# A change to a kernel

A Trainium2 kernel in raw Bass. Each change is traced through the code before it is run; then its result is given, and at the end why.

## The inputs

From the reference program:

~~~python
D_MODEL = 1024
BATCH = 1
SEQ = 256
DEPTH = 2
HEAD_DIM = 64
ROPE_THETA = 500000.0
ROT_DIM = HEAD_DIM // 4
GRID_W = 64
EPS = 1e-6
NEG_INF = -1e30
QBLK = 128
A_HEADS = 3 * D_MODEL // (4 * HEAD_DIM)
A_WIDTH = A_HEADS * HEAD_DIM
A_PATTERNS = ((128, 1), (512, 4), (2048, 16))
B_GROUP_DIM = 64
B_GROUPS = D_MODEL // (4 * B_GROUP_DIM)
B_WIDTH = B_GROUPS * B_GROUP_DIM
B_CHUNK = 128
EVEN_IN = 3 * A_WIDTH + 2 * B_WIDTH
C_HEADS = D_MODEL // (2 * HEAD_DIM)
C_Q_RANK = D_MODEL // 4
C_KV_RANK = D_MODEL // 8
C_NOPE = HEAD_DIM
C_ROPE = HEAD_DIM // 2
C_V = HEAD_DIM
D_HEADS = D_MODEL // (2 * HEAD_DIM)
D_KV_HEADS = 2
D_GROUP = D_HEADS // D_KV_HEADS
D_THETA = 10000.0
ODD_IN = C_Q_RANK + C_KV_RANK + C_ROPE + (D_HEADS + 2 * D_KV_HEADS) * HEAD_DIM
N_EXPERTS = 16
EC_FACTOR = 2
EXPERT_FF = 512
N_Q_HEADS = 8
N_KV_HEADS = 2
GROUP = N_Q_HEADS // N_KV_HEADS
WINDOW = 128
ATTN_BLOCK = WINDOW
Q_WIDTH = N_Q_HEADS * HEAD_DIM
KV_WIDTH = N_KV_HEADS * HEAD_DIM
def setup_inputs(seed=0):
    out = dict(first_inputs(seed))
    for name, value in second_inputs(seed + 1).items():
        if name != "x":
            out[name + "_2"] = value
    return out
def setup_inputs(seed=0):
    import zlib
    import numpy as np
    out = dict(_drawn_inputs(seed))
    spreads = {}
    factors = {'even_gmlp_norm': 2.966,
     'even_b_spatial': 2.881,
     'odd_cq_norm': 8.0,
     'odd_ckv_norm': 8.0,
     'odd_dq_norm': 8.0,
     'odd_dk_norm': 8.0,
     'norm_ffn1_2': 4.677,
     'norm_mix_2': 3.495,
     'norm_ffn2_2': 5.541,
     'attn_sinks_2': 18.126,
     'conv_ln_g_2': 22.343,
     'conv_ln_b_2': 23.126,
     'gate_a_b_2': 51.319,
     'gate_x_b_2': 33.801,
     'norm_final_2': 22.141,
     'conv_b_b_2': 8.0,
     'lru_conv_b_2': 4.944,
     'rel_bias_2': 3.226}
    for name, (base, spread) in spreads.items():
        noise = np.random.default_rng([zlib.crc32(name.encode()), seed]).standard_normal(out[name].shape)
        drawn = base * np.exp(spread * noise) if base else spread * noise
        out[name] = jnp.asarray(drawn.astype(out[name].dtype))
    for name, factor in factors.items():
        out[name] = (out[name] * factor).astype(out[name].dtype)
    return out
~~~

## The kernel

This version passes the check below. Parts that the changes do not touch are left out, as marked.

~~~python
from contextlib import ExitStack
import concourse.bass as bass
import numpy as np
from concourse import mybir
F32 = mybir.dt.float32
F32R = mybir.dt.float32r
ACT = mybir.ActivationFunctionType
ALU = mybir.AluOpType
AX = mybir.AxisListType
P = 128
T = 256
NT = T // P
D = 1024
KD = D // P
SLOT = 4096
RING = 6
EPS, LN_EPS = 1e-6, 1e-5
OFF = -1e30
E, CAP = 16, 32
GRP = P // CAP
FF = 2816
# ... lines 22 to 25 left out
HD = 64
A_HEADS, C_HEADS, G_HEADS, S_HEADS = 12, 8, 8, 8
C_DIM = 96
KW = 31
# ... lines 30 to 33 left out
START, N_SLOTS = {}, 0
for _name, _n in STAGES:
# ... lines 36 to 42 stand in the diff
def columns(parts):
    at, out = 0, {}
# ... lines 45 to 48 left out
PCOL, NPARAM = columns(PARAMS)
CCOL, NCONST = columns(CONSTS)
SPAN = 512
def build(nc, stream, params, consts, buckets, final_rows, x_in, out):
    ctx = ExitStack()
    with ctx:
        def sb(name, shape, dt=F32):
            return ctx.enter_context(nc.sbuf_tensor(name, shape, dt))
        def sem(name):
            return ctx.enter_context(nc.semaphore(name))
# ... lines 59 to 65 left out
        cat = sb("cat", [P, NT, D])
# ... lines 67 to 70 left out
        stat = sb("stat", [P, 256])
        ones = sb("ones", [E, T])
        bank = [ctx.enter_context(nc.psum_tensor(f"bank{i}", [P, 512], F32)) for i in range(8)]
        spread = nc.dram_tensor("spread", [8, SPAN], F32)
        def pc(name):
            return par[:, PCOL[name][0]:PCOL[name][1]]
        def cc(name):
            return con[:, CCOL[name][0]:CCOL[name][1]]
        ident, flip = cc("ident"), cc("flip")
        gains = pc("gains").rearrange("p (n k) -> p n k", k=KD)
        W = work
        def region(at, shape):
            n = int(np.prod(shape))
            ap = W[:, at:at + n]
            if len(shape) == 2:
                return ap.rearrange("p (a b) -> p a b", a=shape[0])
            if len(shape) == 3:
                return ap.rearrange("p (a b c) -> p a b c", a=shape[0], b=shape[1])
            return ap
        def part(name, base, at, shape):
            return nc.alloc_sbuf_tensor_at(name, [P] + shape, F32R, offset=base + 4 * at)
        hT_hi = part("hT_hi", hT_base, 0, [KD, T])
        norm_lo, cat_lo = part("norm_lo", cat_base, 0, [KD, T]), part("cat_lo", xn_base, 0, [KD, T])
        act_hi, act_lo = part("act_hi", work_base, 3072, [2, T]), part("act_lo", work_base, 3584, [2, T])
# ... lines 95 to 102 stand in the diff
        slot_in = [sem(f"slot_in{i}") for i in range(RING)]
        slot_used = [sem(f"slot_used{i}") for i in range(RING)]
# ... lines 105 to 111 left out
        turned = sem("turned")
        turn_out = [sem("turn_out_act"), sem("turn_out_dve")]
        turn_src = sem("turn_src")
# ... lines 115 to 120 left out
        scores_done = sem("scores_done")
        masked_done = sem("masked_done")
        probs_done = sem("probs_done")
# ... lines 124 to 130 stand in the diff
        expert_silu = sem("expert_silu")
        expert_act = sem("expert_act")
# ... lines 133 to 154 left out
        bias_out = sem("bias_out")
# ... lines 156 to 165 left out
        rec_hi, rec_lo = sem("rec_hi"), sem("rec_lo")
        final_in = sem("final_in")
        stored = sem("stored")
        def ge(eng, s, v):
            if v > 0:
                eng.wait_ge(s, v)
        def slot(n):
            return ring[:, n % RING, :]
        def loaded(eng, n):
            eng.wait_ge(slot_in[n % RING], 16 * (n // RING + 1))
        def used(eng, n):
            eng.wait_ge(slot_used[n % RING], n // RING + 1)
# ... lines 178 to 180 left out
        def step(eng, ins):
            ins.then_inc(dve_step, 1)
            dve_steps[0] += 1
            eng.wait_ge(dve_step, dve_steps[0])
        def norm_groups(q):
            groups = []
            for b in range(4):
                pieces = [(xn[:, t, (2 * b + kk) * P:(2 * b + kk + 1) * P], kk * T + t * P, P, P)
                          for kk in range(2) for t in range(NT)]
                outs = [(hT[:, 2 * b + kk, :], (P, kk * T, T), gains[:, q, 2 * b + kk:2 * b + kk + 1])
# ... lines 191 to 199 stand in the diff
            return groups
        def pair_groups(blocks):
            groups = []
# ... lines 203 to 209 left out
        uA = region(0, (NT, FF))
        qkA = region(5632, (12, T))
        A_GROUPS = pair_groups([(lambda t, b=b: uA[:, t, b * P:(b + 1) * P], P, qkA[:, b, :]) for b in range(12)])
# ... lines 213 to 223 left out
        C1_GROUPS = [
            ([(uC[:, t, k * P:(k + 1) * P], k * T + t * P, P, P) for k in range(2) for t in range(NT)],
             [(cT[:, k, :], (P, k * T, T), cg[:, k:k + 1]) for k in range(2)]),
            ([(uC[:, t, 256:384], t * P, P, P) for t in range(NT)], [(cT[:, 2, :], (P, 0, T), cg[:, 2:3])]),
        ]
        C2_GROUPS = pair_groups(
            [(lambda t, h=h: upq[:, t, h * C_DIM:(h + 1) * C_DIM], C_DIM, qcT[0:C_DIM, h, :]) for h in range(C_HEADS)]
            + [(lambda t, h=h: kc[:, t, h, :], C_DIM, kcT[0:C_DIM, h, :]) for h in range(C_HEADS)])
        C3_GROUPS = pair_groups(
            [(lambda t, b=b: uC[:, t, 512 + b * P:640 + b * P], P, dT[:, b, :]) for b in range(4)]
            + [(lambda t, b=b: dkk[:, t, 2 * b:2 * b + 2, :].rearrange("p a b -> p (a b)"), P, dT[:, 4 + b, :])
               for b in range(2)])
# ... lines 236 to 240 left out
        bias_s = region(4728, (S_HEADS, 2 * T))
# ... lines 242 to 246 left out
        S1_GROUPS = pair_groups([(lambda t, b=b: uS[:, t, b * P:(b + 1) * P], P, qkS[:, b, :]) for b in range(4)]
                                + [(lambda t, b=b: dkk[:, t, 2 * b:2 * b + 2, :].rearrange("p a b -> p (a b)"), P,
                                    qkS[:, 4 + b, :]) for b in range(2)])
# ... lines 250 to 272 left out
        top8 = W[0:E, 11296:11304]
        posT = region(11304, (NT, E))
# ... lines 275 to 288 stand in the diff
                signal = turn_lo if name in SPLIT_TURNS else turn_out[g % 2]
                totals[signal.name] = totals.get(signal.name, 0) + 1
                TURN_DONE.append((signal, totals[signal.name]))
        def turn_pe(pe, name, lo=0, hi=None):
            first, end = TURN_AT[name]
            for g in range(first + lo, end if hi is None else first + hi):
                if g >= 4:
                    pe.wait_ge(*TURN_DONE[g - 4])
                for src, at, rows, cols in TURNS[g][0]:
                    last = nc.tensor.transpose(bank[g % 4][0:rows, at:at + cols], src, ident)
                last.then_inc(turned, 1)
        def turn_evac(eng, which, name):
            for g in range(*TURN_AT[name]):
                if g % 2 != which:
                    continue
                eng.wait_ge(turned, g + 1)
                for dst, (rows, at, n), gain in TURNS[g][1]:
                    src = bank[g % 4][0:rows, at:at + n]
                    if which == 0:
                        last = nc.scalar.activation(dst, src, ACT.Copy, scale=1.0 if gain is None else gain)
                    elif gain is None:
                        last = nc.vector.tensor_copy(dst, src)
# ... lines 311 to 318 stand in the diff
                eng.wait_ge(turn_hi, TURN_DONE[g][1])
            low = cat_lo if name.startswith("cat") else norm_lo
            for kk in range(2):
                k = 2 * j + kk
                src, high = bank[g % 4][:, kk * T:(kk + 1) * T], hT_hi[:, k, :]
                gain = None if name.startswith("cat") else gains[:, int(name[1:]), k:k + 1]
                if which == 0:
                    last = nc.scalar.activation(high, src, ACT.Copy, scale=1.0 if gain is None else gain)
                elif gain is None:
                    last = nc.vector.tensor_tensor(low[:, k, :], src, high.bitcast(F32), ALU.subtract)
                else:
                    last = nc.vector.scalar_tensor_tensor(low[:, k, :], src, gain, high.bitcast(F32), ALU.mult,
                                                          ALU.subtract)
            last.then_inc(turn_lo if which else turn_hi, 1)
        def turns_out(eng, name):
            first, end = TURN_AT[name]
            for g in range(max(first, end - 2), end):
                eng.wait_ge(*TURN_DONE[g])
# ... lines 337 to 362 left out
        def split_high(act, name, u, it=0):
# ... lines 364 to 368 left out
            nc.scalar.activation(high_buf(name, u), raw_unit(name, u), ACT.Copy).then_inc(hi_done, 1)
# ... lines 370 to 377 left out
        def low_ready(pe, name, u, it=0):
            n = START[name] + u // 4
            if slot_end(name, u):
                pe.wait_ge(slot_used[n % RING], n // RING + 1 + it)
            else:
# ... lines 383 to 388 stand in the diff
        def up(n, tiles, first, base, stride, width, last):
            return (n, tiles, lambda k: slot(n)[:, base + k * stride:base + k * stride + width],
                    lambda k, t: cT[:, first + k, t * P:(t + 1) * P], width, last)
# ... lines 392 to 408 left out
        def split_stage(m):
            for name in SPLIT_PROJ:
                first, end = PROJ_AT[name]
# ... lines 412 to 420 left out
        def proj_pe(pe, name):
            for m in range(*PROJ_AT[name]):
                n, tiles, rhs, lhs, width, last_use = PROJ[m]
                loaded(pe, n)
                for t in range(NT):
# ... lines 426 to 432 left out
                    else:
# ... lines 434 to 440 stand in the diff
                for t in range(NT):
                    if m >= 2:
                        ge(pe, proj_free[t], freed(m - 2, t))
                if m in LAST_ADDS and name in TAILS:
                    for t in range(NT):
                        for j in range(4):
# ... lines 447 to 451 left out
                            for kk in range(2):
                                for left, right in ((hT_hi, high), (left_lo, high), (hT_hi, low)):
                                    mm = nc.tensor.matmul(proj_bank(m, t)[:, 0:width],
# ... lines 455 to 457 left out
                                                          skip_group_check=True)
# ... lines 459 to 462 left out
                    continue
                for j in range(4):
                    u = 4 * (m - first) + j
# ... lines 466 to 472 stand in the diff
                            for left in (hT_hi, left_lo):
                                nc.tensor.matmul(proj_bank(m, t)[:, 0:width], left[:, 2 * j + kk, t * P:(t + 1) * P],
                                                 high[:, kk, 0:width], start=(j == 0 and kk == 0 and left is hT_hi),
                                                 stop=False, skip_group_check=True)
                    low_ready(pe, name, u)
                    for kk in range(2):
                        for t in range(NT):
                            mm = nc.tensor.matmul(proj_bank(m, t)[:, 0:width], hT_hi[:, 2 * j + kk, t * P:(t + 1) * P],
                                                  low[:, kk, 0:width], start=False, stop=(j == 3 and kk == 1),
                                                  skip_group_check=True)
                    mm.then_inc(unit_used, 1)
        def split_proj(eng, which, name, dst=None, midway=None):
            first, end = PROJ_AT[name]
            part_of = split_low if which else split_high
# ... lines 487 to 493 stand in the diff
                if m + 1 < end:
# ... lines 495 to 498 left out
        def proj_out(eng, m, t):
            if split_stage(m):
                name, c = split_stage(m)
                eng.wait_ge(unit_used, UNIT_BASE[name] + 4 * c + 4)
            elif t == 1 and PROJ[m][5]:
                used(eng, PROJ[m][0])
            else:
                eng.wait_ge(proj_done[t], sum(1 for i in range(m + 1)
                                              if not (t == 1 and PROJ[i][5]) and split_stage(i) is None))
        def proj_copy_one(eng, m, t, dst):
            proj_out(eng, m, t)
            src = proj_bank(m, t)[:, 0:PROJ[m][4]]
            if t == 0:
                nc.scalar.activation(dst, src, ACT.Copy).then_inc(proj_free[t], 1)
            else:
                nc.vector.tensor_copy(dst, src).then_inc(proj_free[t], 1)
        def proj_copy(eng, name, t, dst):
            first, end = PROJ_AT[name]
            for m in range(first, end):
                proj_copy_one(eng, m, t, dst(m - first))
        def projected(eng, name):
            m = PROJ_AT[name][1] - 1
            eng.wait_ge(proj_free[0], freed(m, 0))
            eng.wait_ge(proj_free[1], freed(m, 1))
        def residual_add(v, name):
            first, end = PROJ_AT[name]
            for m in range(first, end):
                for t in range(NT):
                    early = m == end - 1 and t == 0 and name in TAILS
                    if early:
                        v.wait_ge(tail_done, TAILS.index(name) + 1)
# ... lines 530 to 543 left out
        SS, MS, RS = 64, 66, 68
        STAGE_AFTER = {"n2": "c_in", "n4": "ffn0", "n6": "ffn1", "n7": "ffn2", "n9": "ffn3"}
        EARLY = 2
        def norm_act(act, p, name=None):
# ... lines 548 to 554 left out
            if name is not None:
                act.wait_ge(power_out, POWERS[name] + 1)
                nc.scalar.activation(xn[:, 0, :], x[:, 0, :], ACT.Copy, scale=stat[:, RS:RS + 1]).then_inc(xn_done[0], 1)
# ... lines 558 to 561 left out
        def norm_root(v, p, name):
# ... lines 563 to 566 left out
            nc.vector.tensor_scalar(stat[:, MS:MS + 2], stat[:, SS:SS + 2], 1.0 / D, EPS, ALU.mult,
                                    ALU.add).then_inc(power_in, 1)
# ... lines 569 to 593 left out
            return slice(64 * (h % 2), 64 * (h % 2) + 64)
# ... lines 595 to 700 stand in the diff
                h, r = view.shape[1], view.shape[2]
                a, b = region(at, (h, r)), region(at + h * r, (h, r))
# ... lines 703 to 721 left out
        def a_mix_dve(v):
# ... lines 723 to 729 left out
            v.wait_ge(turn_src, 1)
# ... lines 731 to 734 left out
            nc.vector.tensor_scalar(stat[:, 80:88], stat[:, 80:88], 1.0 / HD, EPS, ALU.mult,
                                    ALU.add).then_inc(power_in, 1)
# ... lines 737 to 746 left out
            for g in range(4):
                mixed = bank[0][:, :].rearrange("p (t c) -> p t c", t=NT)[:, :, g * HD:(g + 1) * HD]
                last = nc.vector.scalar_tensor_tensor(cat[:, :, 768 + g * HD:768 + (g + 1) * HD], mixed,
# ... lines 750 to 756 stand in the diff
            split_proj(act, 0, "a_in", lambda c: uA[:, 0, c * 512:c * 512 + PROJ[PROJ_AT["a_in"][0] + c][4]])
            projected(act, "a_in")
# ... lines 759 to 765 stand in the diff
            pe.wait_ge(params_in, 16)
            pe.wait_ge(turn_src, 1)
# ... lines 768 to 771 left out
            for t in range(NT):
                for g in range(4):
# ... lines 774 to 783 stand in the diff
        def c_mix_dve(v):
# ... lines 785 to 791 left out
            nc.vector.tensor_scalar(stat[:, 82:84], stat[:, 82:84], 1.0 / 128, EPS, ALU.mult,
                                    ALU.add).then_inc(power_in, 1)
# ... lines 794 to 799 left out
            last.then_inc(turn_src, 1)
            v.wait_ge(turn_src, 3)
# ... lines 802 to 805 left out
            nc.vector.tensor_scalar(stat[:, 84:104], stat[:, 84:104], 1.0 / HD, EPS, ALU.mult,
                                    ALU.add).then_inc(power_in, 1)
            turn_evac(v, 1, "c1")
            v.wait_ge(power_out, POWERS["heads"] + 1)
# ... lines 810 to 821 left out
            last.then_inc(turn_src, 1)
# ... lines 823 to 834 left out
            last.then_inc(turn_src, 1)
# ... lines 836 to 849 left out
        def c_mix_pe(pe):
            split_proj_pe(pe, "c_in")
            pe.wait_ge(turn_src, 3)
# ... lines 853 to 856 left out
            pe.wait_ge(turn_src, 4)
            turn_pe(pe, "c3")
            pe.wait_ge(turn_src, 5)
# ... lines 860 to 867 stand in the diff
        def moe_pe(pe, l, n0):
# ... lines 869 to 1081 left out
        FFN_TURNS = {"ffn0": "n4", "ffn1": "n6", "ffn2": "n7", "ffn3": "n9"}
# ... lines 1083 to 1164 left out
        def ffn_dve(v, i):
# ... lines 1166 to 1189 left out
            for t in range(NT):
                if t == 0:
                    v.wait_ge(tail_done, TAILS.index(name) + 1)
# ... lines 1193 to 1200 left out
        def s_mix_pe(pe):
            n0 = START["s_in"]
            pe.wait_ge(bucket_in, 32)
            nc.tensor.matmul(bank[0][0:8, :], pc("relb")[0:32, :], onehot, start=True, stop=True).then_inc(spread_done, 1)
# ... lines 1205 to 1226 left out
            pe.wait_ge(turn_src, 6)
            turn_pe(pe, "s1")
            turns_out(pe, "s1")
# ... lines 1230 to 1243 stand in the diff
            act.wait_ge(spread_ready, 1)
            act.dma_start(spread.ap(), spread_sb).then_inc(spread_out, 16)
            act.wait_ge(spread_out, 16)
            for t in range(NT):
                src = bass.AP(tensor=spread, offset=P - P * t, ap=[[1, P], [SPAN, S_HEADS], [1, T]])
                act.dma_start(rows_s[:, :, t * T:(t + 1) * T], src).then_inc(rows_in, 16)
            for c in range(4):
# ... lines 1251 to 1254 left out
                ge(act, wide_dve, c - 1)
                nc.scalar.activation(gate_s[:, c % 2, :], bank[4 + c][:, T:2 * T], ACT.Sigmoid).then_inc(wide_act, 1)
# ... lines 1257 to 1263 stand in the diff
                act.wait_ge(ln_done, 1)
                nc.scalar.activation(cat[:, :, 512:1024], cat[:, :, 512:1024], ACT.Silu).then_inc(conv_cat, 1)
# ... lines 1266 to 1272 stand in the diff
            nc.vector.tensor_tensor(spread_sb, bank[0][0:8, :], off_mask, ALU.add).then_inc(spread_ready, 1)
            def gated(c):
# ... lines 1275 to 1277 left out
            convw = pc("convw").rearrange("p (c j) -> p c j", c=4)
            def taps(first, end):
                for i in range(first, end):
                    j, c = TAPS[i]
                    g = glu[:, c, j:j + T]
                    if j == 0:
                        v.wait_ge(wide_dve, c + 1)
                        tap = nc.vector.tensor_scalar(conv_s[c], g, convw[:, c, 0:1], pc("convb")[:, c:c + 1],
                                                      ALU.mult, ALU.add)
                    else:
                        v.wait_ge(tap_done, i - 1)
                        tap = nc.vector.scalar_tensor_tensor(conv_s[c], g, convw[:, c, j:j + 1], conv_s[c],
                                                             ALU.mult, ALU.add)
                    tap.then_inc(conv_done if i == 4 * KW - 1 else tap_done, 1)
# ... lines 1292 to 1299 left out
            for t in range(NT):
                for b in range(4):
                    last = nc.vector.tensor_copy(dkk[:, t, b, :], uS[:, t, 512 + (b // 2) * HD:576 + (b // 2) * HD])
# ... lines 1303 to 1309 stand in the diff
            step(v, last)
            for t in range(NT):
                last = nc.vector.bn_aggr(stat[:, 148 + 2 * t:150 + 2 * t], stat[:, 136 + 6 * t:142 + 6 * t])
            step(v, last)
            nc.vector.tensor_scalar(stat[:, 80:84], stat[:, 148:152], LN_EPS, None, ALU.add).then_inc(power_in, 1)
# ... lines 1315 to 1320 left out
            step(v, nc.vector.tensor_tensor(ct, ct, pc("lng").unsqueeze(1).to_broadcast([P, NT, 512]), ALU.mult))
            nc.vector.tensor_tensor(ct, ct, pc("lnb").unsqueeze(1).to_broadcast([P, NT, 512]), ALU.add)\
# ... lines 1323 to 1328 left out
        def r_mix_pe(pe):
            n0 = START["r_in"]
# ... lines 1331 to 1612 left out
def constant_columns():
    pos = np.arange(T)
    def tiles(a):
        return a.reshape(NT, P, -1).transpose(1, 0, 2).reshape(P, -1)
# ... lines 1617 to 1620 left out
    count = sum(((gap % d == 0) & (np.abs(gap) // d <= w // (2 * d))).astype(np.int64)
# ... lines 1622 to 1628 stand in the diff
    }
    return np.concatenate([parts[name].reshape(P, n) for name, n in CONSTS], 1).astype(np.float32)
def bucket_rows():
# ... lines 1632 to 1638 left out
    return np.concatenate([onehot, np.tile(window, (8, 1))], 0)
def by_tile(v):
    return v.reshape(-1, P).T
def rows(v):
    return np.broadcast_to(v.reshape(1, -1), (P, v.size))
def param_columns(i):
    gains = [i["norm_mix"][0], i["norm_ffn"][0], i["norm_mix"][1], i["norm_ffn"][1], i["norm_ffn1_2"][0],
             i["norm_mix_2"][0], i["norm_ffn2_2"][0], i["norm_ffn1_2"][1], i["norm_mix_2"][1], i["norm_ffn2_2"][1]]
    relb = np.zeros((P, 8), np.float32)
    relb[0:32] = i["rel_bias_2"]
    parts = {
        "gains": np.concatenate([by_tile(g) for g in gains], 1),
        "router": i["moe_w_router"].reshape(2, KD, P, E).transpose(2, 0, 1, 3),
        "gmlp": rows(i["even_gmlp_norm"][0]),
# ... lines 1653 to 1659 stand in the diff
        "gab": by_tile(i["gate_a_b_2"][0]), "gxb": by_tile(i["gate_x_b_2"][0]), "lam": by_tile(i["lru_lambda_2"][0]),
    }
    return np.ascontiguousarray(np.concatenate([parts[name].reshape(P, n) for name, n in PARAMS], 1))
def weight_stream(i):
    s = np.zeros((N_SLOTS, P, SLOT), np.float32)
    def put(n, pieces):
        w, at = s[n].reshape(P, KD, 512), 0
# ... lines 1667 to 1733 left out
~~~

## The check

Each version is built for the chip and then run in the instruction-level simulator with its race detector on. The run must end, and the outputs must be finite and agree with the reference within bounds. A version can fail by a data race, a semaphore race, a deadlock, NaN or inf, wrong values, a read of memory that it has not written, or a refusal by the build. The simulator fills memory that was never written with NaN and refuses most reads of bytes that still belong to an earlier tile.

## Change 1, to the kernel above

~~~diff
--- before.py
+++ after.py
@@ -36,7 +36,7 @@
     START[_name] = N_SLOTS
     N_SLOTS += _n
 PARAMS = [("gains", 10 * KD), ("router", 2 * KD * E), ("gmlp", 256), ("wsT", 4 * P), ("bs", 4), ("cgain", 3),
-          ("dgain", 640), ("sinks", 8), ("relb", 8), ("convw", 4 * KW), ("convb", 4), ("lng", 512), ("lnb", 512),
+          ("dgain", 640), ("sinks", 16), ("relb", 8), ("convw", 4 * KW), ("convb", 4), ("lng", 512), ("lnb", 512),
           ("rconvw", KD * LW), ("rconvb", KD), ("gab", KD), ("gxb", KD), ("lam", KD)]
 CONSTS = [("ident", P), ("flip", P), ("band", 2 * T), ("ropeA", 4 * 16), ("ropeC", 4 * 32), ("ropeD", 4 * 64),
           ("iota", CAP), ("half", 32)]
@@ -95,8 +95,8 @@
         unit_hi, unit_lo = part("unit_hi", work_base, 5632, [SPLIT, UNIT]), part("unit_lo", work_base, 9728, [SPLIT, UNIT])
         few_hi, few_lo = part("few_hi", cat_base, 0, [2, UNIT]), part("few_lo", work_base, 12312, [2, UNIT])
         TMP = 14848 - 3072
-        probs = region(TMP, (3, NT * T))
-        probsT = region(TMP + 2048, (2, 512))
+        probs = region(TMP, (3, 2, NT * T))
+        PROBS_T = {"a": region(9728, (2, 2 * NT * T)), "s": region(9728, (2, 2 * NT * T)), "c": cat}
         const_in = sem("const_in")
         params_in = sem("params_in")
         x_loaded = sem("x_loaded")
@@ -124,7 +124,8 @@
         probs_turned = sem("probs_turned")
         probsT_done = sem("probsT_done")
         heads_done = sem("heads_done")
-        cat_done = sem("cat_done")
+        norm_done = sem("norm_done")
+        cat_hi, cat_low = sem("cat_hi"), sem("cat_low")
         route_pe, route_act, route_dve = sem("route_pe"), sem("route_act"), sem("route_dve")
         staged = sem("staged")
         expert_gu = sem("expert_gu")
@@ -191,9 +192,9 @@
                         for kk in range(2)]
                 groups.append((pieces, outs))
             return groups
-        def cat_groups():
+        def cat_groups(first):
             groups = []
-            for b in range(4):
+            for b in range(first, 4):
                 pieces = [(cat[:, t, (2 * b + kk) * P:(2 * b + kk + 1) * P], kk * T + t * P, P, P)
                           for kk in range(2) for t in range(NT)]
                 groups.append((pieces, [(hT[:, 2 * b:2 * b + 2, :].rearrange("p a b -> p (a b)"), (P, 0, 512), None)]))
@@ -275,14 +276,14 @@
         silu_f = region(2048, (2, T))
         act_f = region(2560, (2, T))
         TURNS, TURN_AT = [], {}
-        for name, groups in (("n0", norm_groups(0)), ("a", A_GROUPS), ("cat_a", cat_groups()), ("n1", norm_groups(1)),
-                             ("n2", norm_groups(2)), ("c1", C1_GROUPS), ("c3", C3_GROUPS), ("c2", C2_GROUPS), ("cat_c", cat_groups()),
+        for name, groups in (("n0", norm_groups(0)), ("a", A_GROUPS), ("cat_a", cat_groups(3)), ("n1", norm_groups(1)),
+                             ("n2", norm_groups(2)), ("c1", C1_GROUPS), ("c3", C3_GROUPS), ("c2", C2_GROUPS),
                              ("n3", norm_groups(3)), ("n4", norm_groups(4)), ("n5", norm_groups(5)),
-                             ("s1", S1_GROUPS), ("cat_s", cat_groups()), ("n6", norm_groups(6)),
+                             ("s1", S1_GROUPS), ("cat_s", cat_groups(2)), ("n6", norm_groups(6)),
                              ("n7", norm_groups(7)), ("n8", norm_groups(8)), ("n9", norm_groups(9))):
             TURN_AT[name] = (len(TURNS), len(TURNS) + len(groups))
             TURNS += groups
-        SPLIT_TURNS = ("n0", "cat_a", "n2", "cat_c", "n4", "cat_s", "n6", "n7", "n9")
+        SPLIT_TURNS = ("n0", "cat_a", "n2", "n4", "cat_s", "n6", "n7", "n9")
         TURN_DONE, totals = [], {}
         for name, (first, end) in TURN_AT.items():
             for g in range(first, end):
@@ -311,8 +312,9 @@
                     else:
                         last = nc.vector.tensor_scalar(dst, src, gain, None, ALU.mult)
                 last.then_inc(turn_out[which], 1)
+        CAT_FROM = {"cat_a": 3, "cat_s": 2}
         def split_evac(eng, which, name, j):
-            g = TURN_AT[name][0] + j
+            g = TURN_AT[name][0] + j - CAT_FROM.get(name, 0)
             if which == 0:
                 eng.wait_ge(turned, g + 1)
             else:
@@ -383,6 +385,15 @@
                 pe.wait_ge(lo_done, LOW_BASE[name] + low_count(name, u) + (PASS_UNITS - RING) * it)
         PROJ, PROJ_AT = [], {}
         SPLIT_PROJ = {"a_in": "n0", "a_out": "cat_a", "c_in": "n2", "c_out": "cat_c", "s_out": "cat_s", "r_out": None}
+        TURNED_FROM = {"cat_a": 3, "cat_c": 4, "cat_s": 2}
+        def left_ready(pe, name, j):
+            turns = SPLIT_PROJ[name]
+            if turns is None:
+                pe.wait_ge(rec_lo, j + 1)
+            elif j < TURNED_FROM.get(turns, 0):
+                pe.wait_ge(cat_low, PAIR_AT[turns[-1]] + 2 * j + 2)
+            else:
+                pe.wait_ge(*TURN_DONE[TURN_AT[turns][0] + j - TURNED_FROM.get(turns, 0)])
         def plain(n, width, last=True):
             w = slot(n).rearrange("p (k n) -> p k n", k=KD)
             return (n, KD, lambda k: w[:, k, 0:width], lambda k, t: hT[:, k, t * P:(t + 1) * P], width, last)
@@ -434,7 +445,6 @@
                         mm.then_inc(proj_done[t], 1)
         def split_proj_pe(pe, name):
             first, end = PROJ_AT[name]
-            turns = TURN_AT[SPLIT_PROJ[name]][0] if SPLIT_PROJ[name] else None
             left_lo = norm_lo if name in ("a_in", "c_in") else cat_lo
             for m in range(first, end):
                 width = PROJ[m][4]
@@ -466,7 +476,7 @@
                     high = high_buf(name, u).rearrange("p (k c) -> p k c", k=2)
                     low = low_buf(name, u).rearrange("p (k c) -> p k c", k=2)
                     if m == first:
-                        pe.wait_ge(*(TURN_DONE[turns + j] if SPLIT_PROJ[name] else (rec_lo, j + 1)))
+                        left_ready(pe, name, j)
                     high_ready(pe, name, u)
                     for kk in range(2):
                         for t in range(NT):
@@ -487,7 +497,8 @@
             for j in range(4):
                 if j == 2 and midway is not None:
                     midway()
-                split_evac(eng, which, SPLIT_PROJ[name], j)
+                if j >= TURNED_FROM.get(SPLIT_PROJ[name], 0):
+                    split_evac(eng, which, SPLIT_PROJ[name], j)
                 if j >= EARLY or name not in STAGE_AFTER.values():
                     part_of(eng, name, j)
             for m in range(first, end):
@@ -595,106 +606,163 @@
         band = cc("band")
         HEADS = {
             "a": [(qkA[half_rows(h), h // 2, :], qkA[half_rows(h), 6 + h // 2, :],
-                   lambda s, h=h: uA[:, s, 1536 + h * HD:1536 + (h + 1) * HD], HD ** -0.5, band, None, h * HD)
+                   lambda s, h=h: uA[:, s, 1536 + h * HD:1536 + (h + 1) * HD], HD ** -0.5, lambda t: band[:, t * T:(t + 1) * T])
                   for h in range(A_HEADS)],
             "c": [(qcT[0:C_DIM, h, :], kcT[0:C_DIM, h, :], lambda s, h=h: upkv[:, s, h * P + HD:(h + 1) * P],
-                   C_DIM ** -0.5, None, None, h * HD) for h in range(C_HEADS)]
+                   C_DIM ** -0.5, None) for h in range(C_HEADS)]
                  + [(dT[half_rows(h), h // 2, :], dT[half_rows(h), 4 + h // 4, :],
                      lambda s, h=h: uC[:, s, 1152 + (h // 4) * HD:1152 + (h // 4 + 1) * HD],
-                     HD ** -0.5, None, None, 512 + h * HD) for h in range(G_HEADS)],
+                     HD ** -0.5, None) for h in range(G_HEADS)],
             "s": [(qkS[half_rows(h), h // 2, :], qkS[half_rows(h), 4 + h // 4, :],
                    lambda s, h=h: uS[:, s, 640 + (h // 4) * HD:640 + (h // 4 + 1) * HD],
-                   HD ** -0.5, bias_s[:, h, :], h, h * HD) for h in range(S_HEADS)],
+                   HD ** -0.5, lambda t, h=h: bias_s[:, h, t * T:(t + 1) * T]) for h in range(S_HEADS)],
         }
-        HEAD_AT = {"a": 0, "c": A_HEADS, "s": A_HEADS + C_HEADS + G_HEADS}
-        SINK_NEG = 128
-        def attend_pe(pe, name):
-            g0, heads = HEAD_AT[name], HEADS[name]
-            for i in range(len(heads) + 3):
-                if i < len(heads):
-                    g, (q, k, *_) = g0 + i, heads[i]
-                    ge(pe, masked_done, g - 1)
+        PAIRS = {name: len(heads) // 2 for name, heads in HEADS.items()}
+        PAIR_AT = {"a": 0, "c": PAIRS["a"], "s": PAIRS["a"] + PAIRS["c"]}
+        SINK_NEG = 216
+        def pair_stat(g, what):
+            at = 20 * (g % 3) + 4 * ("top", "sums", "sink", "sink_exp", "rsum").index(what)
+            return stat[:, at:at + 4]
+        def score_bank(g, hh):
+            return bank[4 + 2 * (g % 2) + hh]
+        def scores_pe(pe, name, i):
+            g, heads = PAIR_AT[name] + i, HEADS[name][2 * i:2 * i + 2]
+            ge(pe, probs_done, g - 1)
+            for t in range(NT):
+                for hh, (q, k, *_) in enumerate(heads):
+                    mm = nc.tensor.matmul(score_bank(g, hh)[:, t * T:(t + 1) * T], q[:, t * P:(t + 1) * P], k,
+                                          start=True, stop=True)
+            mm.then_inc(scores_done, 1)
+        def turn_probs_pe(pe, name, i):
+            g = PAIR_AT[name] + i
+            pe.wait_ge(norm_done, g + 1)
+            for hh in range(2):
+                ge(pe, probsT_done, 2 * g - 1 + hh)
+                for s in range(NT):
                     for t in range(NT):
-                        mm = nc.tensor.matmul(bank[4 + g % 2][:, t * T:(t + 1) * T], q[:, t * P:(t + 1) * P], k,
-                                              start=True, stop=True)
-                    mm.then_inc(scores_done, 1)
-                if 2 <= i < len(heads) + 2:
-                    g = g0 + i - 2
-                    pe.wait_ge(probs_done, g + 1)
-                    ge(pe, probsT_done, g - 1)
-                    for s in range(NT):
-                        for t in range(NT):
-                            mm = nc.tensor.matmul(bank[6 + g % 2][:, s * T + t * P:s * T + (t + 1) * P],
-                                                  probs[:, g % 3, t * T + s * P:t * T + (s + 1) * P], ident,
-                                                  start=True, stop=True)
-                    mm.then_inc(probs_turned, 1)
-                if i >= 3:
-                    g, v = g0 + i - 3, heads[i - 3][2]
-                    pe.wait_ge(probsT_done, g + 1)
-                    ge(pe, cat_done, g - 1)
-                    for t in range(NT):
-                        for s in range(NT):
-                            mm = nc.tensor.matmul(bank[2 + g % 2][:, t * HD:(t + 1) * HD],
-                                                  probsT[:, g % 2, s * T + t * P:s * T + (t + 1) * P], v(s),
-                                                  start=(s == 0), stop=(s == NT - 1))
-                    mm.then_inc(heads_done, 1)
-        def attend_act(act, name):
-            g0, heads = HEAD_AT[name], HEADS[name]
-            for i in range(len(heads) + 2):
-                if i < len(heads):
-                    g, at = g0 + i, 16 * ((g0 + i) % 4)
-                    act.wait_ge(masked_done, g + 1)
-                    for t in range(NT):
-                        row = probs[:, g % 3, t * T:(t + 1) * T]
-                        last = nc.scalar.activation(row, row, ACT.Exp, bias=stat[:, at + t:at + t + 1],
-                                                    accum_out=stat[:, at + 2 + t:at + 3 + t])
-                    if heads[i][5] is not None:
-                        last = nc.scalar.activation(stat[:, at + 6:at + 8], stat[:, at + 4:at + 6], ACT.Exp)
-                    last.then_inc(probs_done, 1)
+                        mm = nc.tensor.transpose(bank[hh][:, s * T + t * P:s * T + (t + 1) * P],
+                                                 probs[:, g % 3, hh, t * T + s * P:t * T + (s + 1) * P], ident)
+                mm.then_inc(probs_turned, 1)
+        def weigh_pe(pe, name, i):
+            g, heads = PAIR_AT[name] + i, HEADS[name][2 * i:2 * i + 2]
+            ge(pe, cat_low, g - 1)
+            for s in range(NT):
+                for hh in range(2):
+                    if s == 0:
+                        pe.wait_ge(probsT_done, 2 * g + hh + 1)
+                    at = hh * NT * T + s * T
+                    mm = nc.tensor.matmul(bank[2 + g % 2][64 * hh:64 * hh + 64, 0:T], heads[hh][2](s),
+                                          PROBS_T[name][:, g % 2, at:at + T], start=(s == 0), stop=(s == NT - 1),
+                                          skip_group_check=True)
+            mm.then_inc(heads_done, 1)
+        def attend_pe(pe, name, between=None):
+            n = PAIRS[name]
+            scores_pe(pe, name, 0)
+            scores_pe(pe, name, 1)
+            if between is not None:
+                between()
+            for i in range(n):
+                if i >= 1 and i + 1 < n:
+                    scores_pe(pe, name, i + 1)
+                turn_probs_pe(pe, name, i)
+                if i >= 1:
+                    weigh_pe(pe, name, i - 1)
+            weigh_pe(pe, name, n - 1)
+        def exp_act(act, name, i):
+            g, heads = PAIR_AT[name] + i, HEADS[name][2 * i:2 * i + 2]
+            act.wait_ge(masked_done, g + 1)
+            top, sums = pair_stat(g, "top"), pair_stat(g, "sums")
+            for hh, head in enumerate(heads):
+                for t in range(NT):
+                    row, c = probs[:, g % 3, hh, t * T:(t + 1) * T], 2 * hh + t
+                    masked = head[4] is not None
+                    src = row if masked else score_bank(g, hh)[:, t * T:(t + 1) * T]
+                    last = nc.scalar.activation(row, src, ACT.Exp, bias=top[:, c:c + 1], scale=1.0 if masked else head[3],
+                                                accum_out=sums[:, c:c + 1])
+            if name == "s":
+                last = nc.scalar.activation(pair_stat(g, "sink_exp"), pair_stat(g, "sink"), ACT.Exp)
+            last.then_inc(probs_done, 1)
+        def probsT_act(act, name, i):
+            g = PAIR_AT[name] + i
+            ge(act, heads_done, g - 1)
+            for hh in range(2):
+                act.wait_ge(probs_turned, 2 * g + hh + 1)
+                nc.scalar.activation(PROBS_T[name][:, g % 2, hh * 512:(hh + 1) * 512], bank[hh][:, :],
+                                     ACT.Copy).then_inc(probsT_done, 1)
+        def heads_hi_act(act, name, i):
+            g = PAIR_AT[name] + i
+            act.wait_ge(heads_done, g + 1)
+            nc.scalar.activation(hT_hi[:, i, :], bank[2 + g % 2][:, 0:T], ACT.Copy).then_inc(cat_hi, 1)
+        def attend_act(act, name, between=None):
+            n = PAIRS[name]
+            for i in range(n):
+                exp_act(act, name, i)
+                if i == 0 and between is not None:
+                    between()
+                if i >= 1:
+                    probsT_act(act, name, i - 1)
                 if i >= 2:
-                    g = g0 + i - 2
-                    act.wait_ge(probs_turned, g + 1)
-                    ge(act, heads_done, g - 1)
-                    nc.scalar.activation(probsT[:, g % 2, :], bank[6 + g % 2][:, :], ACT.Copy).then_inc(probsT_done, 1)
-        def attend_dve(v, name, between=None):
-            g0, heads = HEAD_AT[name], HEADS[name]
-            for i in range(len(heads) + 3):
-                if i < len(heads):
-                    scale, bias, sink = heads[i][3:6]
-                    g, at = g0 + i, 16 * ((g0 + i) % 4)
-                    v.wait_ge(scores_done, g + 1)
-                    ge(v, probs_turned, g - 2)
-                    if bias is None:
-                        step(v, nc.vector.tensor_scalar(probs[:, g % 3, :], bank[4 + g % 2][:, :], scale, None,
-                                                        ALU.mult))
-                    else:
-                        step(v, nc.vector.scalar_tensor_tensor(probs[:, g % 3, :], bank[4 + g % 2][:, :], scale,
-                                                               bias, ALU.mult, ALU.add))
-                    top = nc.vector.tensor_reduce(stat[:, at:at + 2],
-                                                  probs[:, g % 3, :].rearrange("p (t s) -> p t s", t=NT), AX.X,
-                                                  ALU.max, negate=True)
-                    if sink is not None:
-                        step(v, top)
-                        step(v, nc.vector.tensor_scalar(stat[:, at:at + 2], stat[:, at:at + 2],
-                                                        stat[:, SINK_NEG + sink:SINK_NEG + sink + 1], None, ALU.min))
-                        top = nc.vector.tensor_scalar(stat[:, at + 4:at + 6], stat[:, at:at + 2],
-                                                      pc("sinks")[:, sink:sink + 1], None, ALU.add)
-                    top.then_inc(masked_done, 1)
-                if i >= 3:
-                    g, at = g0 + i - 3, 16 * ((g0 + i - 3) % 4)
-                    v.wait_ge(probs_done, g + 1)
-                    sums = stat[:, at + 2:at + 4]
-                    if heads[i - 3][5] is not None:
-                        step(v, nc.vector.tensor_tensor(sums, sums, stat[:, at + 6:at + 8], ALU.add))
-                    step(v, nc.vector.reciprocal(stat[:, at + 8:at + 10], sums))
-                    v.wait_ge(heads_done, g + 1)
-                    col = heads[i - 3][6]
-                    nc.vector.tensor_tensor(cat[:, :, col:col + HD],
-                                            bank[2 + g % 2][:, 0:NT * HD].rearrange("p (t c) -> p t c", t=NT),
-                                            stat[:, at + 8:at + 10].unsqueeze(2).to_broadcast([P, NT, HD]),
-                                            ALU.mult).then_inc(cat_done, 1)
+                    heads_hi_act(act, name, i - 2)
+            probsT_act(act, name, n - 1)
+            heads_hi_act(act, name, n - 2)
+            heads_hi_act(act, name, n - 1)
+        def masked_dve(v, name, i):
+            g, heads = PAIR_AT[name] + i, HEADS[name][2 * i:2 * i + 2]
+            v.wait_ge(scores_done, g + 1)
+            top = pair_stat(g, "top")
+            for hh, head in enumerate(heads):
+                if head[4] is None:
+                    last = nc.vector.tensor_reduce(top[:, 2 * hh:2 * hh + 2],
+                                                   score_bank(g, hh)[:, :].rearrange("p (t s) -> p t s", t=NT), AX.X,
+                                                   ALU.max)
+                    continue
+                ge(v, probs_turned, 2 * (g - 2))
+                for t in range(NT):
+                    c = 2 * hh + t
+                    last = nc.vector.tensor_tensor_reduce(probs[:, g % 3, hh, t * T:(t + 1) * T],
+                                                          score_bank(g, hh)[:, t * T:(t + 1) * T], head[4](t), head[3], OFF,
+                                                          ALU.add, ALU.max, top[:, c:c + 1])
+            step(v, last)
+            if name == "s":
+                step(v, nc.vector.scalar_tensor_tensor(top, top, -1.0, stat[:, SINK_NEG + 4 * i:SINK_NEG + 4 * i + 4],
+                                                       ALU.mult, ALU.min))
+                last = nc.vector.tensor_tensor(pair_stat(g, "sink"), top, pc("sinks")[:, 4 * i:4 * i + 4], ALU.add)
+            else:
+                last = nc.vector.tensor_scalar(top, top, -heads[0][3] if heads[0][4] is None else -1.0, None, ALU.mult)
+            last.then_inc(masked_done, 1)
+        def norm_probs_dve(v, name, i):
+            g = PAIR_AT[name] + i
+            v.wait_ge(probs_done, g + 1)
+            sums, rsum = pair_stat(g, "sums"), pair_stat(g, "rsum")
+            if name == "s":
+                step(v, nc.vector.tensor_tensor(sums, sums, pair_stat(g, "sink_exp"), ALU.add))
+            step(v, nc.vector.reciprocal(rsum, sums))
+            for hh in range(2):
+                for t in range(NT):
+                    row, c = probs[:, g % 3, hh, t * T:(t + 1) * T], 2 * hh + t
+                    last = nc.vector.tensor_scalar(row, row, rsum[:, c:c + 1], None, ALU.mult)
+            last.then_inc(norm_done, 1)
+        def heads_lo_dve(v, name, i):
+            g = PAIR_AT[name] + i
+            v.wait_ge(cat_hi, g + 1)
+            nc.vector.tensor_tensor(cat_lo[:, i, :], bank[2 + g % 2][:, 0:T], hT_hi[:, i, :].bitcast(F32),
+                                    ALU.subtract).then_inc(cat_low, 1)
+        def attend_dve(v, name, between=None, first=None):
+            n = PAIRS[name]
+            masked_dve(v, name, 0)
+            masked_dve(v, name, 1)
+            if first is not None:
+                first()
+            for i in range(n):
+                norm_probs_dve(v, name, i)
+                if i >= 1 and i + 1 < n:
+                    masked_dve(v, name, i + 1)
+                if i >= 2:
+                    heads_lo_dve(v, name, i - 2)
                 if between is not None:
                     between(i)
+            heads_lo_dve(v, name, n - 2)
+            heads_lo_dve(v, name, n - 1)
         def rope(v, items, half, signal=None, at=TMP):
             temps = []
             for view, cos, sin in items:
@@ -750,7 +818,7 @@
                                                       pc("bs")[:, g:g + 1], gate_u[:, :, g * HD:(g + 1) * HD],
                                                       ALU.add, ALU.mult)
             last.then_inc(turn_src, 1)
-            attend_dve(v, "a")
+            attend_dve(v, "a", first=lambda: split_evac(v, 1, "cat_a", 3))
             split_proj(v, 1, "a_out")
             residual_add(v, "a_out")
         def a_mix_act(act):
@@ -759,7 +827,7 @@
             act.wait_ge(params_in, 16)
             nc.scalar.activation(uA[:, :, 2304:2816], uA[:, :, 2304:2816], ACT.Gelu_apprx_tanh).then_inc(gelu_done, 1)
             turn_evac(act, 0, "a")
-            attend_act(act, "a")
+            attend_act(act, "a", lambda: split_evac(act, 0, "cat_a", 3))
             split_proj(act, 0, "a_out")
         def a_mix_pe(pe):
             split_proj_pe(pe, "a_in")
@@ -774,10 +842,11 @@
                     mm = nc.tensor.matmul(bank[0][:, t * 256 + g * HD:t * 256 + (g + 1) * HD], wsT[:, g, :],
                                           gate_v[:, t, g * HD:(g + 1) * HD], start=True, stop=True)
             mm.then_inc(gating_done, 1)
-            attend_pe(pe, "a")
-            pe.wait_ge(turn_src, 2)
-            pe.wait_ge(cat_done, HEAD_AT["a"] + A_HEADS)
-            turn_pe(pe, "cat_a")
+            def gated_turn():
+                pe.wait_ge(turn_src, 2)
+                turn_pe(pe, "cat_a")
+                pe.wait_ge(*TURN_DONE[TURN_AT["cat_a"][0]])
+            attend_pe(pe, "a", gated_turn)
             split_proj_pe(pe, "a_out")
         ropeC = cc("ropeC").rearrange("p (n t c) -> p n t c", n=2, t=NT)
         ropeD = cc("ropeD").rearrange("p (n t c) -> p n t c", n=2, t=NT)
@@ -860,8 +929,6 @@
             turn_pe(pe, "c2")
             turns_out(pe, "c2")
             attend_pe(pe, "c")
-            pe.wait_ge(cat_done, HEAD_AT["c"] + C_HEADS + G_HEADS)
-            turn_pe(pe, "cat_c")
             split_proj_pe(pe, "c_out")
         router = pc("router").rearrange("p (l k e) -> p l k e", l=2, k=KD)
         iota = cc("iota")
@@ -1230,14 +1297,13 @@
             pe.wait_ge(bias_out, S_HEADS)
             attend_pe(pe, "s")
             pe.wait_ge(conv_done, 1)
+            pe.wait_ge(cat_low, PAIR_AT["s"] + PAIRS["s"])
             for t in range(NT):
                 for c in range(4):
                     mm = nc.tensor.transpose(conv_bank[t][:, c * P:(c + 1) * P], conv_s[c][:, t * P:(t + 1) * P], ident)
             mm.then_inc(conv_turned, 1)
-            pe.wait_ge(cat_done, HEAD_AT["s"] + S_HEADS)
-            turn_pe(pe, "cat_s", 0, 2)
             pe.wait_ge(conv_cat, 1)
-            turn_pe(pe, "cat_s", 2, 4)
+            turn_pe(pe, "cat_s")
             split_proj_pe(pe, "s_out")
         def s_mix_act(act):
             n0 = START["s_in"]
@@ -1257,7 +1323,7 @@
             proj_copy(act, "s_in", 0, lambda c: (uS[:, 0, 0:512], uS[:, 0, 512:768])[c])
             for h in range(S_HEADS):
                 act.wait_ge(bias_done, h + 1)
-                nc.scalar.activation(bias_s[:, h, :], bank[4 + h % 4][:, :], ACT.Copy).then_inc(bias_out, 1)
+                nc.scalar.activation(bias_s[:, h, :], bank[4 + h % 4][:, :], ACT.Copy, scale=HD ** 0.5).then_inc(bias_out, 1)
             turn_evac(act, 0, "s1")
             attend_act(act, "s")
             def conv_silu():
@@ -1266,7 +1332,7 @@
             split_proj(act, 0, "s_out", midway=conv_silu)
         def s_mix_dve(v):
             v.wait_ge(x_ready, 4)
-            step(v, nc.vector.tensor_scalar(stat[:, SINK_NEG:SINK_NEG + 8], pc("sinks"), -1.0, None, ALU.mult))
+            step(v, nc.vector.tensor_scalar(stat[:, SINK_NEG:SINK_NEG + 16], pc("sinks"), -1.0, None, ALU.mult))
             nc.vector.memset(gluf, 0.0)
             v.wait_ge(spread_done, 1)
             v.wait_ge(bucket_in, 32)
@@ -1303,7 +1369,7 @@
             last.then_inc(turn_src, 1)
             taps(84, 104)
             turn_evac(v, 1, "s1")
-            attend_dve(v, "s", lambda i: taps(104 + 2 * i, min(106 + 2 * i, 4 * KW)))
+            attend_dve(v, "s", lambda i: taps(104 + 5 * i, 109 + 5 * i))
             v.wait_ge(conv_turned, 1)
             for t in range(NT):
                 last = nc.vector.bn_stats(stat[:, 136 + 6 * t:142 + 6 * t], conv_bank[t][:, :])
@@ -1622,7 +1688,7 @@
                 for w, d in ((128, 1), (512, 4), (2048, 16)))
     band = np.where(count > 0, np.log(np.maximum(count, 1)), OFF).astype(np.float32)
     parts = {
-        "ident": np.eye(P), "flip": np.eye(P)[::-1], "band": tiles(band),
+        "ident": np.eye(P), "flip": np.eye(P)[::-1], "band": tiles(band * 8),
         "ropeA": table([rope_table(pos, 16, 500000.0)]), "ropeC": table([rope_table(pos, 32, 500000.0)]),
         "ropeD": table([rope_table(pos // 64, 32, 10000.0), rope_table(pos % 64, 32, 10000.0)]),
         "iota": np.tile(np.arange(CAP), (P, 1)), "half": np.full((P, 32), -0.5),
@@ -1653,7 +1719,7 @@
         "wsT": i["even_w_spatial"][0].transpose(2, 0, 1), "bs": i["even_b_spatial"][0].T,
         "cgain": np.concatenate([by_tile(i["odd_cq_norm"][0]), by_tile(i["odd_ckv_norm"][0])], 1),
         "dgain": np.concatenate([rows(i["odd_dq_norm"][0])] * 8 + [rows(i["odd_dk_norm"][0])] * 2, 1),
-        "sinks": rows(i["attn_sinks_2"][0]), "relb": relb,
+        "sinks": rows(np.repeat(i["attn_sinks_2"][0], NT)), "relb": relb,
         "convw": i["conv_b_w_2"][0].reshape(KW, 4, P).transpose(2, 1, 0), "convb": by_tile(i["conv_b_b_2"][0]),
         "lng": rows(i["conv_ln_g_2"][0]), "lnb": rows(i["conv_ln_b_2"][0]),
         "rconvw": i["lru_conv_w_2"][0].reshape(LW, KD, P).transpose(2, 1, 0), "rconvb": by_tile(i["lru_conv_b_2"][0]),
~~~

### Trace

1. Hunks in order.
 - PARAMS: `sinks` 8 to 16 columns.
 - `probs` becomes (3,2,512); `PROBS_T` per mixer replaces `probsT`.
 - Semaphores: `cat_done` goes; `norm_done`, `cat_hi`, `cat_low` come.
 - `cat_groups(first)`; `cat_c` leaves TURNS, `cat_a` keeps 1 group, `cat_s` 2.
 - `split_evac` subtracts `CAT_FROM`; `left_ready` replaces the inline wait; `split_proj` skips some evacuations.
 - Attention rewritten over pairs: banks 0/1 hold turned probabilities, 2/3 weighed heads, 4..7 scores; `SINK_NEG` 216.
 - Mixers a, c, s adapt; `band` and `bias_s` scaled by 8; 5 taps per pair; sinks repeated.

2. Space. `probs` spans 11776 + 3072 = 14848, the same end as the old 11776 + 2048 + 1024. `PROBS_T` for a and s is 9728..11776, ending where `probs` begins. For c it is `cat`, [P,2,1024], so `[:, g%2, at:at+T]` fits. The parameters grow by 32 bytes per partition. Does anything live in 9728..11776? In a, `qkA` ends at 5632+3072 = 8704; the gate regions are left out. In s, `bias_s` is 4728..8824 and other regions are left out; `bias_out` is waited before attention. No printed line collides.

3. Statistics. `pair_stat` ends at 20*2+16+4 = 60, below SS = 64. `SINK_NEG` 216..232 lies inside 256 and clears bn_stats at 136..148. Slot reuse is g%3: `masked_dve` of i+1 follows `norm_probs_dve` of i, which waits `probs_done` g+1, so the exp of pair g-3 has read its `top` and `sink`. Exp of pair g overwrites `sums` only after `masked_done`, later than the stepped reciprocal of g-3. Closed.

4. Pair loop, dependencies by hand for a.
 PE: S0 S1, cat turn, T0; S2 T1 W0; S3 T2 W1; S4 T3 W2.
 DVE: M0 M1, evacuation, N0; N1 M2; N2 M3 L0; N3 M4 L1.
 ACT: E0, evacuation; E1 P0; E2 P1 H0; E3 P2 H1.
 S2 wants `probs_done` 1 (E0). T1 wants `norm_done` 2 and `probsT_done` 1, given by P0 after T0. M3 wants `probs_turned` 2 (T0). W2 wants `cat_low` 1 (L0), which wants H0, which wants W0. P2 wants `heads_done` 1. The tail P5 H4 H5 and L4 L5 meets W5, whose `cat_low` 4 comes from L3 at i=5. No cycle; n=4 and n=8 have the same shape.

5. Is `probs` overwritten early in c, where `masked_dve` skips the `probs_turned` wait? Exp writes it there. ACT issues E(g) after P(g-2), whose `probs_turned` wait was 2(g-2)+2, so T(g-3) has finished. In a and s the wait `2 * (g - 2)` covers both halves of g-3. `PROBS_T` slot g%2 is guarded by `ge(act, heads_done, g - 1)`, which is W(g-2).

6. Bank conflicts. T(g) into `bank[hh]` waits `2 * g - 1 + hh`, the copy of that same bank for g-1. Score banks wait `probs_done` g-1, which follows both the DVE and ACT reads. `bank[2 + g % 2]` waits `cat_low` g-1; ACT reads it first and DVE only after `cat_hi`. The two heads of W start accumulations in quadrants 0-1 and 2-3 of one bank; the Trainium skill's PSUM page says groups in different quadrants of one bank are independent. The interleaved starts therefore do not clear each other.

7. TURNS renumbered. n0 0-4, a 4-10, cat_a 10, n1 11-15, n2 15-19, c1 19-21, c3 21-24, c2 24-32, n3..n5 32-44, s1 44-47, cat_s 47-49. cat_a uses bank 2. Gating sits in bank 0 and has been read by `turn_src` 2; W0 uses bank 2 after PE waits `TURN_DONE[10]`. Bank 1 held g=9, evacuated by DVE before `attend_dve`. cat_s uses banks 3 and 0 after `cat_low` 18 and `conv_cat`. In c, `turns_out` waits for g=30 and 31. Is the shift of banks harmful elsewhere? The n5 turns against `spread_done` in bank 0 depend on left-out lines; bank 0 was also among the four n5 banks before, at g=48 instead of g=40, but the printed lines do not settle that order.

8. Mid-attention turn in a. E0 needs M0 only, then ACT waits `turned` 11. PE sends it after S1 and `turn_src` 2. DVE then waits `turn_hi` after M1. `split_evac` with j=3 gives g=10 and k=6,7; heads fill k=0..5. `left_ready` j=0..2 waits `cat_low` 2, 4, 6 and j=3 `TURN_DONE[10]`. For c the waits are 8, 10, 12, 14 of a final 14; for s 16 and 18, then groups 47 and 48. Good.

9. Early writes to `hT_hi` and `cat_lo`. During attention these overwrite `hT` and `xn`. In a and c the input projection has been copied out before attention starts. In s, `xn` and `hT` might be shared with `conv_s`, whose definition is left out. The conv taps run alongside `heads_lo_dve`; a `conv_s` placed in the first half of `xn` would be destroyed. Not printed, so this remains a risk only.

10. Weight splits now start sooner, since `split_evac` is skipped. `unit_hi` 5632..9728 overlies `qkA` and part of `bias_s`; ACT writes it after `heads_hi_act(n-1)`, which waits the final `heads_done`, so scores and masks are over. `unit_lo` 9728..13824 overlies `PROBS_T` and `probs`; DVE reaches it after its last `cat_hi` wait, which follows the last W. Closed by those two waits.

11. Arithmetic. (score + 8·band)/8 equals score/8 + band; `bias_s` carries HD**0.5 = 8 likewise. That reading takes the scale in `tensor_tensor_reduce` as applied after the add, which the scaling of both tables matches. The maximum seeds at OFF. In c, `top` becomes -scale·max and exp uses the same scale; pairs never mix C and D heads because 8 is even. Sinks: column 4i + 2hh + t of `np.repeat(…, 2)` is head 2i+hh. The s step takes min(-top, -sink), then adds the sink. Normalising before weighing equals dividing afterwards.

12. Turned layout: `bank[hh]` column s*T+t*P receives keys s by queries t; W reads hh*512+s*T, width 256, so the output is [64 head dims, 256 queries] on partitions 64hh. `hT_hi[:, i]` is then cat columns 128i.. transposed, with head 2i at rows 0..63. Correct.

13. Operands. The masked pass has one PSUM input and one SBUF input, legal for the Vector engine under the PSUM page's one-PSUM-input rule. GpSimd is not involved. Taps: 104+5i to 109+5i for i=0..3 ends at 124 = 4·31, so `conv_done` fires.

14. Removed waits: `cat_done` had its printed uses in a, c and s; all are replaced. c needs no turn since all 8 pairs fill k=0..7. In c `cat` held `norm_lo`, whose last reader is c_in, copied out before the heads exist.

15. Weighing: no printed line fails. The riskiest new access is the early weight split over `probs` and `PROBS_T`, closed by `v.wait_ge(cat_hi, g + 1)` behind `heads_done`. Remaining doubt lies with unseen placement of `conv_s`, the gate regions, and the n5 bank shift. A pass is expected.

Verdict before the run: it passes the check (chance of passing: 75 in 100).

### Result

The version failed with a data race.

~~~text
PsumBankConflict: PSUM bank conflict (core 0): Activation READ(bank2) and the earlier DVE READ(bank2) both use PSUM bank 2, partitions 0-31, and nothing orders them: the earlier instruction is DVE instruction #158 and engine Activation is only synchronized with DVE instructions through #157.
Prior Instruction I-2057 : DVE TensorTensor wait:S[cat_hi]>=5 out=[dt.float32r@cat_lo_51_set+1024:[[2048, 128], [1, 256]]] in=[dt.float32@bank2_set:[[512, 128], [1, 256]], dt.float32@hT_hi_49_set+1024:[[2048, 128], [1, 256]]] op=AluOpType.subtract  update:S[cat_low]++1
Current Instruction I-313 : ACT Activation wait:S[turned]>=11 out=[dt.float32r@hT_hi_49_set+1536:[[2048, 128], [1, 256]]] in=[dt.float32@bank2_set:[[512, 128], [1, 256]], 0, 1, 0] func=ActivationFunctionType.Copy 
~~~

## Trying a fix

The prior instruction is the Vector engine's `heads_lo_dve` of pair 4: `cat_hi` >= 5, bank 2, offset 1024 = k 4. The current one is Activation's `split_evac` of group 10: `turned` >= 11, bank 10 % 4 = 2, offset 1536 = k 6. Run from `attend_act`, it would precede `cat_hi` 5. But `split_proj` calls `split_evac` again for `a_out`, since `j >= TURNED_FROM.get(...)` holds at j = 3. Its `turned` wait has long been met, and bank 2 now holds pair 4's heads. Both engines thus evacuate group 10 twice, overwriting k 6 and 7 and raising `turn_hi` and `turn_lo` once too often. The added condition in `split_proj` is the fault. Each group needs one evacuation; raising `TURNED_FROM` would break `left_ready`. `cat_s` has no early call and `cat_c` no turns.

~~~diff
--- before.py
+++ after.py
@@ -498,5 +498,5 @@
                 if j == 2 and midway is not None:
                     midway()
-                if j >= TURNED_FROM.get(SPLIT_PROJ[name], 0):
+                if SPLIT_PROJ[name] != "cat_a" and j >= TURNED_FROM.get(SPLIT_PROJ[name], 0):
                     split_evac(eng, which, SPLIT_PROJ[name], j)
                 if j >= EARLY or name not in STAGE_AFTER.values():
~~~

Group 10 is then evacuated once per engine, right after its turn and before W0 reuses bank 2, because PE waits for `TURN_DONE[10]`. The totals of `turn_hi` and `turn_lo` match `TURN_DONE` again for later norms. `left_ready` at j = 3 still finds its count. No wait for a missing increment appears. The remaining risk is what the early failure hid: left-out placements such as `conv_s` beside `cat_lo`, and the shifted banks of later turns. Chance of passing: 80 in 100.

The patched version passed the check.

The run confirms that the second evacuation was the fault and that nothing else the check can see was hidden behind it; the patched version was not run on a chip. The patch cures the fault: it removes a duplicate and adds no wait, and it gives up no part of the change. No other printed place needs mending. For k 7 the second copy reads columns 256 to 511, which `weigh_pe` leaves alone, so only k 6 would change value.

## Why change 1 failed

The rule that decides the case is the one on the Trainium skill's PSUM page: two engines that access one bank and quadrant at once collide, reads against reads included. A wait for a count that was reached long ago orders nothing against the bank's new owner.

Before the change, `cat_a` was turned only after the wait for `cat_done`, when attention had finished with bank 2. Each group was evacuated once, from `split_proj`, and the pending `turned` wait ordered that read.

A chip is harmed: a collision is possible, and the late copy also puts a pair's heads into k = 6, likely giving wrong values (not run). With the extra counts, later waits on `turn_hi` and `turn_lo` can pass a group early.

The trace in hindsight. Step 10 says without limit that `split_evac` is skipped; for `a_out` that is false at `j` = 3, where the filter lets the call through. Step 8 treats the evacuation inside attention as the only one. Neither ran the changed loop of `split_proj` for `a_out`, one value of `j` at a time. Both call sites are printed, and so is the bank: step 7 put `cat_a` in bank 2, and step 1 put the weighed heads in banks 2 and 3. Counting the evacuations against the single turn sent by PE would have shown two against one on each engine.

Step 6 listed ACT first and DVE second as the readers of `bank[2 + g % 2]` and left out the second `split_evac`. Step 15's "no printed line fails" is false: it ranked unseen placements as the doubt, though the fault was in printed lines, and the patched version passed with those placements as they were.

To carry over. When a change moves a PSUM evacuation to an earlier call, run the old loop with its new filter and count that each turned group is evacuated once per engine; a second call's wait on a count already reached orders nothing against the bank's new owner.
